# A change to a kernel

A Trainium2 kernel in raw Bass. Each change is traced through the code before it is run; then its result is given, and at the end why.

## The inputs

From the reference program:

~~~python
D_MODEL = 1024
BATCH = 1
SEQ = 512
DEPTH = 1
DEC_BATCH = 8
DEC_SEQ = 4
PAST_LEN = 2048
PAGE_SIZE = 128
HEAD_DIM = 64
HEADS_PER_GROUP = 8
DIL_GROUPS = ((128, 1), (512, 4), (2048, 16))
N_DIL = len(DIL_GROUPS)
N_ATTN_HEADS = N_DIL * HEADS_PER_GROUP
ATTN_WIDTH = N_ATTN_HEADS * HEAD_DIM
ATTN_OUT = HEADS_PER_GROUP * HEAD_DIM
ROT_DIM = HEAD_DIM // 4
ROPE_THETA = 500000.0
QUERY_BLOCK = 128
CONV_WIDTH = D_MODEL
CONV_K = 3
N_EXPERT_GROUPS = 4
EXPERTS_PER_GROUP = 4
TOP_K_IN_GROUP = 2
D_EXPERT = 512
RMS_EPS = 1e-6
IN_COLS = 3 * CONV_WIDTH + 3 * ATTN_WIDTH + 2 * D_MODEL
kernel_name = 'hybrid_conv_dilattn_hmoe_step'
~~~

The reference program's inputs, by name, type and shape:

~~~text
x_prompt: float32 [1, 512, 1024]
x_sample: float32 [8, 4, 1024]
cache_k1: float32 [1, 8, 128, 8, 64]
cache_v1: float32 [1, 8, 128, 8, 64]
cache_k2: float32 [1, 8, 512, 8, 64]
cache_v2: float32 [1, 8, 512, 8, 64]
cache_k3: float32 [1, 8, 2048, 8, 64]
cache_v3: float32 [1, 8, 2048, 8, 64]
state_conv: float32 [1, 8, 2, 1024]
c_prompt: float32 [1, 1024]
c_sample: float32 [8, 1024]
norm1_g: float32 [1, 1024]
norm2_g: float32 [1, 1024]
normf_g: float32 [1024]
w_ada: float32 [1, 1024, 6144]
b_ada: float32 [1, 6144]
w_in: float32 [1, 1024, 9728]
conv_w: float32 [1, 3, 1024]
w_conv_out: float32 [1, 1024, 1024]
w_attn_out: float32 [1, 512, 1024]
w_o: float32 [1, 1024, 1024]
w_rg: float32 [1, 1024, 4]
b_rg: float32 [1, 4]
w_re: float32 [1, 1024, 16]
b_re: float32 [1, 16]
w1: float32 [1, 4, 4, 1024, 512]
w3: float32 [1, 4, 4, 1024, 512]
w2: float32 [1, 4, 4, 512, 1024]
~~~

## The kernel

This version passes the check below. Parts that the changes do not touch are left out, as marked.

~~~python
from contextlib import ExitStack
import concourse.bass as bass
from concourse import mybir
F32 = mybir.dt.float32
F32R = mybir.dt.float32r
BF16 = mybir.dt.bfloat16
U16 = mybir.dt.uint16
I32 = mybir.dt.int32
ALU = mybir.AluOpType
ACT = mybir.ActivationFunctionType
AX = mybir.AxisListType
P = 128
D = 1024
KC = D // P
SEQ = 512
DEC_B, DEC_T = 8, 4
NS = DEC_B * DEC_T
NT = SEQ + NS
HALF = NT // 2
TILES = SEQ // P
# ... lines 21 to 23 left out
AC = HEADS * HD // P
WINDOWS = (128, 512, 2048)
SCALE = HD ** -0.5
EPS = 1e-6
NEG = -3.0e38
NE, DE = 16, 512
# ... lines 30 to 34 left out
TABLE = 32
# ... lines 36 to 43 left out
A0, C0 = B_P, B_P + A_P
D0 = C0 + C_P
# ... lines 46 to 54 stand in the diff
KEYS_P = SEQ + 2 * P
KEYS_S = 2 * SEQ + P + GROUPS * NS
ROT = 8
def _build(nc, x_prompt, x_sample, cache_k1, cache_v1, cache_k2, cache_v2, cache_k3, cache_v3,
# ... lines 59 to 70 left out
    class Region:
        def __init__(self, at):
            self.at = at
        def __call__(self, name, shape, dt=F32):
            n = 2 if dt in (BF16, U16) else 4
            for s in shape[1:]:
                n *= s
            t = nc.alloc_sbuf_tensor_at(name, shape, dt, offset=self.at)
            self.at += -(-n // 32) * 32
            assert self.at <= top, (name, self.at, top)
            return t
# ... lines 82 to 91 stand in the diff
    stat = keep("stat", [P, 8])
    rstd = keep("rstd", [P, 8])
# ... lines 94 to 102 stand in the diff
    wlo = keep("wlo", [P, RING, KC, P], F32R)
    c_region = keep.at
    QB = keep("QB", [P, GROUPS, AC, DEC_B, NS])
    kTn = keep("kTn", [P, GROUPS, AC, NS])
# ... lines 107 to 117 stand in the diff
    maskp = r("maskp", [P, TILES, KEYS_P], U16)
    qT = r("qT", [P, 2, GROUPS, NT])
    kT = r("kT", [P, 2, GROUPS, NT])
# ... lines 121 to 128 left out
    nb = r("nb", [P, 2])
# ... lines 130 to 183 left out
    toks = r("toks", [NS, 3, D])
    wr = r("wr", [P, KC, 20])
    tri = r("tri", [P, P])
    tri_b = r("tri_b", [P, P], BF16)
# ... lines 188 to 194 stand in the diff
    lgT = Region(sqj_at)("lgT", [20, 2, P])
    r = Region(h2_at)
    h2 = r("h2", [P, TILES + 1, D])
    lg_at = r.at
# ... lines 199 to 226 left out
    e2Lo = Region(e2_at)("e2Lo", [P, 2, FC, D], F32R)
    r = Region(h2_at)
    e2Hi = r("e2Hi", [P, FC, D], F32R)
    hidHi = r("hidHi", [P, FC, TS], F32R)
# ... lines 231 to 238 stand in the diff
    yb2 = r("yb2", [P, TILES + 1, D])
    junk3 = r("junk3", [P, D])
    psum = nc.alloc_psum_tensor("psum", [P, 8, 512], F32)
    BANK_S, BANK_PT, BANK_O, BANK_KV, BANK_MISC = 2, 4, 5, 6, 7
# ... lines 243 to 245 left out
    wada = w_ada[0].rearrange("(k p) n -> p k n", p=P)
# ... lines 247 to 253 left out
    w2_v = w2[0].rearrange("g e (k p) f -> (g e) p k f", p=P)
    xp_v = x_prompt[0].rearrange("(n b a) d -> a b n d", b=4, a=TILES)
# ... lines 256 to 261 stand in the diff
            g, kv = divmod(j, 3)
            col = COL_Q + GROUPS * AC * P * kv + AC * P * g + P * c
            return win[:, :, col:col + P]
        if m < C0:
            f, j = divmod(m - A0, 3)
            return win[:, :, D * j + P * f:D * j + P * f + P]
        assert m >= D0
        return wo[:, :, P * (m - D0):P * (m - D0) + P]
# ... lines 270 to 278 left out
    for g in (2, 1):
# ... lines 280 to 282 left out
        for b in range(DEC_B):
            for kv in range(1 if g == 2 else 2):
                for i in range(parts):
                    src = caches[g][kv][0, b, DEC_T + i * n:DEC_T + (i + 1) * n].rearrange("r h d -> (r h d)")
                    dst = sample_kv[g][kv][0, b, i * n:(i + 1) * n].rearrange("r h d -> (r h d)")
                    SHIFTS.append((dst.rearrange("(x y) -> x y", x=64), src.rearrange("(x y) -> x y", x=64)))
    for kv in range(2):
        src = caches[0][kv][0, :, DEC_T:].rearrange("b r h d -> b (r h d)")
        dst = sample_kv[0][kv][0, :, 0:WINDOWS[0] - DEC_T].rearrange("b r h d -> b (r h d)")
# ... lines 292 to 299 left out
        half, kv, j, g = kv_units[w]
# ... lines 301 to 319 left out
    with ExitStack() as ctx:
        def sem(name):
            return ctx.enter_context(nc.semaphore(name))
# ... lines 323 to 329 stand in the diff
        first_ev = sem("first_ev")
        ada_pe = sem("ada_pe")
        ada_ev = sem("ada_ev")
        mrow_done = sem("mrow_done")
        mT_pe = sem("mT_pe")
        sq_done = sem("sq_done")
        ms_done = sem("ms_done")
        sqrt_done = sem("sqrt_done")
# ... lines 338 to 344 stand in the diff
        dve_local = sem("dve_local")
        hi_done = sem("hi_done")
# ... lines 347 to 360 left out
        misc_ev = sem("misc_ev")
# ... lines 362 to 405 left out
        late_in = sem("late_in")
# ... lines 407 to 465 left out
        def misc_use(G, part):
            m = G // 2
# ... lines 468 to 475 stand in the diff
        def _(sp):
            sp.dma_start(ident[:, :], k_ident).then_inc(cst_in, 16)
            sp.dma_start(ctok[0:1, :], c_prompt).then_inc(cst_in, 16)
            sp.dma_start(ctok[1:9, :], c_sample).then_inc(cst_in, 16)
            sp.dma_start(rows[0:48, :], b_ada[0].rearrange("(c p) -> c p", p=P)).then_inc(cst_in, 16)
            sp.dma_start(rows[48:56, :], norm1_g[0].rearrange("(c p) -> c p", p=P)).then_inc(cst_in, 16)
# ... lines 482 to 511 stand in the diff
                else:
# ... lines 513 to 517 left out
                    sp.dma_start(zdst, zsrc.to_broadcast([TS, 2 * (n1 - n0), 512])).then_inc(xz_out, 16)
            for m in range(C0, C0 + RING):
                sp.wait_ge(lo_done, m - RING + 1)
                src, dst = branch_source(m - C0, slice(0, P))
                sp.dma_start(dst, src).then_inc(raw_in[m % RING], 16)
# ... lines 523 to 527 left out
            for w, (half, kv, j, g) in enumerate(kv_units):
# ... lines 529 to 535 left out
                src = cache_source(w)
                dst = kvr[:, w % RING, 0:kv_tiles(g) * 512]
                if g == 2:
                    dst = dst.rearrange("p (r n) -> p r n", n=512)
                sp.dma_start(dst, src).then_inc(kv_in[w % RING], 16)
            def shift_v3(b, j):
                n = (WINDOWS[2] - DEC_T) // 4
                src = cache_v3[0, b, DEC_T + j * n:DEC_T + (j + 1) * n].rearrange("b r h d -> (b r h d)")
                dst = v3_s[0, b, j * n:(j + 1) * n].rearrange("b r h d -> (b r h d)")
                sp.dma_start(dst.rearrange("(x y) -> x y", x=64), src.rearrange("(x y) -> x y", x=64))\
                    .then_inc(shift_out, 16)
            with sp.Fori(0, KC - 1) as f:
                for j in range(RING):
                    shift_v3(bass.ds(f, 1), j)
                    sp.wait_ge(lo_done, 4 * f + (C0 + j + 1))
                    src, dst = branch_source(j, bass.ds(f * P + P, P))
                    sp.dma_start(dst, src).then_inc(raw_in[j], 16)
            for m in range(D0, N_P):
                sp.wait_ge(lo_done, m - RING + 1)
                sp.dma_start(wraw[:, m % RING], piece_source(m)).then_inc(raw_in[m % RING], 16)
                if m == D0 + RING - 1:
                    sp.wait_ge(grp, 2 * D0)
                    sp.wait_ge(g_lo, 2 * KC)
                    for a in range(TILES):
                        for b in range(4):
                            sp.dma_start(x2[32 * b:32 * b + 32, a, :], xp_v[a, b]).then_inc(xr_in, 16)
                    sp.dma_start(x2[0:NS, TILES, :], xs_v).then_inc(xr_in, 16)
            sp.dma_start(tri[:, :], k_tri).then_inc(late_in, 16)
            sp.dma_start(cst[:, :], k_small).then_inc(late_in, 16)
            sp.dma_start(sel[:, :], k_sel).then_inc(late_in, 16)
            sp.dma_start(wr[:, :, 0:4], w_rg[0].rearrange("(k p) n -> p k n", p=P)).then_inc(late_in, 16)
            sp.dma_start(wr[:, :, 4:20], w_re[0].rearrange("(k p) n -> p k n", p=P)).then_inc(late_in, 16)
            sp.dma_start(br[:, 0:4], b_rg.to_broadcast([P, 4])).then_inc(late_in, 16)
            sp.dma_start(br[:, 4:20], b_re.to_broadcast([P, 16])).then_inc(late_in, 16)
            sp.dma_start(e1[:, 0], w1_v[0]).then_inc(e1_in[0], 16)
            sp.dma_start(e3[:, 0], w3_v[0]).then_inc(e3_in[0], 16)
            sp.dma_start(e1[:, 1], w1_v[1]).then_inc(e1_in[1], 16)
# ... lines 573 to 587 stand in the diff
            sp.wait_ge(h2_done, TILES + 1)
            sp.dma_start(tokt[:, 0, :], normf_g.rearrange("(a n) -> a n", a=1).to_broadcast([P, D])).then_inc(nf_in, 16)
# ... lines 590 to 593 left out
            with sp.Fori(1, pairs) as jp:
                for q in range(2):
                    e = sp.value_load(tab[0:1, bass.ds(2 * jp + q, 1)], min_val=0, max_val=NE - 1)
                    sp.wait_ge(a_pe, 2 * jp + (q - 1))
                    sp.dma_start(e1[:, q], w1_v[bass.ds(e, 1)].rearrange("e p k f -> (e p) k f")).then_inc(e1_in[q], 16)
                    sp.wait_ge(ab_pe, 2 * jp + (q + 1))
                    sp.dma_start(e3[:, q], w3_v[bass.ds(e, 1)].rearrange("e p k f -> (e p) k f")).then_inc(e3_in[q], 16)
# ... lines 601 to 619 left out
        def _(pe):
            pe.wait_ge(cst_in, 128)
            pe.transpose(psum[:, 0, 0:88], rows[:, :], ident[0:88, 0:88]).then_inc(first_T, 1)
            pe.wait_ge(silu_done, 1)
            for k in range(KC):
                mm = pe.transpose(psum[:, 1, 16 * k:16 * k + 9], ctok[:, P * k:P * k + P], ident[0:9, 0:9])
            mm.then_inc(first_T, 1)
# ... lines 627 to 667 stand in the diff
                mm.then_inc(grp, 1)
            def keys_values_T(G):
# ... lines 670 to 673 left out
                if kind(m) == "k":
# ... lines 675 to 677 left out
                    src = kT[:, c % 2, g, :]
                else:
# ... lines 680 to 682 left out
                    src = vf[:, :]
# ... lines 684 to 688 left out
                at = 0 if kind(m) == "k" else NS * g
# ... lines 690 to 740 left out
            for G in range(2 * C0):
                m, t = divmod(G, 2)
                if misc_use(G, 0):
# ... lines 744 to 762 stand in the diff
                mm = pe.transpose(psum[0:18, 6 + k // 4, P * (k % 4):P * (k % 4) + P], last2[:, k, :], ident[:, :])
# ... lines 764 to 838 left out
            with pe.Fori(0, KC) as f:
                for j in range(RING):
# ... lines 841 to 843 left out
                    xhi, xlo = ((ybHi, ybLo), (hHi, hLo), (oHi, oLo), (hHi, hLo))[j]
# ... lines 845 to 854 left out
            for m in range(D0, N_P):
# ... lines 856 to 861 left out
                if 1 <= f < 5:
# ... lines 863 to 865 left out
                    src, rows_n = (bcp, P) if f % 2 else (bcs, NS)
# ... lines 867 to 889 left out
            pe.wait_ge(late_in, 128)
# ... lines 891 to 902 left out
                    router_T(tt - 2)
# ... lines 904 to 915 stand in the diff
                for s in range(tt + 1):
                    kk = P if s < TILES else NS
                    pe.matmul(psum[0:n, 5, 16 * tt:16 * tt + 16], (ones_b if s < tt else tri_b)[0:kk, 0:n],
                              chosen[0:kk, s, :], start=(s == 0), stop=(s == tt))
            for s in range(TILES + 1):
                kk = P if s < TILES else NS
# ... lines 922 to 930 stand in the diff
                        mm = pe.matmul(psum[0:rows_n, banks[n], :], sel[:, cols], gate2[:, 512 * n:512 * n + 512],
# ... lines 932 to 935 left out
            pe.sem_inc(ab_pe, 2)
            pe.sem_inc(ye_pe, 4)
            pe.sem_inc(xgT_pe, 1)
# ... lines 939 to 946 left out
            with pe.Fori(0, pairs) as jp:
                for q in range(2):
# ... lines 949 to 962 left out
                    for n in range(2):
# ... lines 964 to 972 left out
                                               start=(part == 0 and fc == 0), stop=(part == 2 and fc == FC - 1))
# ... lines 974 to 979 stand in the diff
            act.wait_ge(x_in, 16 * (4 * TILES + 1))
            for tt in range(TILES + 1):
                n = P if tt < TILES else NS
                if tt:
                    act.wait_ge(sq_done, tt)
                act.activation(junk[0:n, :], xt[0:n, tt, :], ACT.Square,
                               accum_out=stat[0:n, tt:tt + 1]).then_inc(sq_done, 1)
            act.wait_ge(ms_done, 1)
            act.activation(rstd[:, :], stat[:, :], ACT.Sqrt).then_inc(sqrt_done, 1)
            act.wait_ge(rec_done, 1)
# ... lines 990 to 996 stand in the diff
                    act.wait_ge(grp, pe_groups)
# ... lines 998 to 1022 stand in the diff
                    if m + LEAD < C0:
                        split_hi_at(m + LEAD)
                    if 2 <= m < B_P + 2 and kind(m - 2) == "v":
# ... lines 1026 to 1031 left out
                        act.activation(Vt[:, c % 2, :, g, :], psum[:, BANK_KV, :].rearrange("p (a n) -> p a n", n=P),
                                       ACT.Copy).then_inc(vt_ev, 1)
# ... lines 1034 to 1052 left out
                if kind(m) in "qkvu":
                    act.wait_ge(grp, G + 1)
                    if kind(m) in "qk":
# ... lines 1056 to 1058 left out
                        dst = rb[:, t, :]
                    elif kind(m) == "v":
                        if m >= 3:
                            act.wait_ge(kn_pe, 2 * (m // 3))
                        dst = vf[:, HALF * t:HALF * t + HALF]
                    else:
# ... lines 1065 to 1067 left out
                        dst = u_sb[:, t, :]
# ... lines 1069 to 1118 left out
            for tt in range(TILES + 1):
# ... lines 1120 to 1123 left out
                src = psum[:, 2 * (tt % 2):2 * (tt % 2) + 2, :].rearrange("p b (k n) -> p (b k) n", n=P)
# ... lines 1125 to 1134 left out
            with act.Fori(0, pairs) as jp:
                for q in range(2):
# ... lines 1137 to 1150 left out
                    act.dma_start(y_rows[bass.ds((2 * jp + q) * TS, TS), :], yev[:, q, :]).then_inc(ye_out[q], 16)
            def first_choice(tt):
                n = P if tt < TILES else NS
                act.wait_ge(yg_in[tt], 32)
                act.activation(ya[0:n, tt], ya[0:n, tt], ACT.Copy, scale=cw[0:n, 0, tt:tt + 1]).then_inc(ya_done, 1)
            first_choice(0)
            for tt in range(TILES + 2):
                if tt:
# ... lines 1159 to 1163 left out
                    act.activation(junk3[0:n, :], x2[0:n, a, :], ACT.Square,
                                   accum_out=stat[0:n, a:a + 1]).then_inc(f_sq, 1)
                if tt < TILES:
                    first_choice(tt + 1)
                if tt:
                    act.wait_ge(ms_done, a + 3)
                    act.activation(rstd[0:n, a:a + 1], stat[0:n, a:a + 1], ACT.Sqrt).then_inc(sqrt_done, 1)
                    act.wait_ge(rec_done, a + 3)
                    act.activation(x2[0:n, a, :], x2[0:n, a, :], ACT.Copy, scale=rstd[0:n, a:a + 1]).then_inc(xn_done, 1)
        @block.vector
        def _(dve):
            local = [0]
            def own(ins):
                local[0] += 1
# ... lines 1178 to 1189 stand in the diff
            dve.wait_ge(first_ev, 3)
            def split_lo(slot, count):
# ... lines 1192 to 1251 stand in the diff
                g, kv = divmod(j, 3)
                R = 4 * (m // 3) + 2 * kv + t
# ... lines 1254 to 1258 left out
                dve.tensor_tensor((kT if kv else qT)[:, c % 2, g, HALF * t:HALF * t + HALF], t1[:, t, :],
                                  shb[:, t, :], ALU.add).then_inc(rope_done, 1)
# ... lines 1261 to 1291 left out
            for G in range(2 * C0):
# ... lines 1293 to 1314 left out
                if t == 0:
# ... lines 1316 to 1322 left out
                    if u:
# ... lines 1324 to 1331 left out
                        dve.tensor_tensor_reduce(out=pr[:, s], in0=score[:, 0:KEYS_P], in1=maskp[:, a].bitcast(BF16),
                                                 scale=1.0, scalar=NEG, op0=ALU.add, op1=ALU.max,
                                                 accum_out=nmx[:, s:s + 1]).then_inc(s_mx, 1)
                        dve.wait_ge(s_mx, n + 1)
                        dve.tensor_scalar(nb[:, s:s + 1], nmx[:, s:s + 1], -SCALE, None, ALU.mult).then_inc(s_nb, 1)
                else:
                    u = unit_at(step)
                    if u:
# ... lines 1340 to 1342 left out
                        dve.tensor_scalar(pr[:, s], pr[:, s], ri[:, s:s + 1], None, ALU.mult).then_inc(p_done, 1)
                    u = unit_at(step - 1)
                    if u:
                        dve.wait_ge(ptb_pe, u[0] + 1)
                        if u[0] >= 1:
# ... lines 1348 to 1363 stand in the diff
                    R = 4 * (m // 3) + 2 * (m % 3) + t
                    dve.wait_ge(bank_free[t], m + 1)
# ... lines 1366 to 1414 left out
            for half in range(2):
# ... lines 1416 to 1429 left out
                for hh in range(2):
                    part = slice(HD * hh, HD * hh + HD)
                    src = psum[part, 4, 0:P].rearrange("p (k j n) -> p k j n", k=AC, j=4)[:, :, :, 4 * hh:4 * hh + 4]
# ... lines 1433 to 1583 left out
            dve.sem_inc(slot_done, 1)
            shape = [1, TABLE, NE]
# ... lines 1586 to 1592 left out
            own(dve.tensor_tensor(eidf[:, 32:32 + more], ends[0:1, 4, NE - 1:NE].to_broadcast([1, more]),
                                  cst[0:1, 16:16 + more], ALU.is_gt))
            own(dve.tensor_reduce(eidf[:, 47:48], eidf[:, 32:32 + more], AX.X, ALU.add))
# ... lines 1596 to 1605 stand in the diff
            dve.wait_ge(rt_act, 2)
            own(dve.tensor_scalar(rs1[:, 1], rs1[:, 0], 1.0, None, ALU.add))
            own(dve.reciprocal(rs1[:, 2], rs1[:, 1]))
            own(dve.tensor_tensor(cw[:, 0], rs1[:, 6], rs1[:, 2], ALU.mult))
            own(dve.tensor_tensor(cw[:, 1], cw[:, 0], rs1[:, 0], ALU.mult))
            pairs = dve.value_load(tab[0:1, TABLE:TABLE + 1], min_val=NE // 2, max_val=MAX_PAIRS)
            dve.sem_inc(hid_done, 2)
            dve.sem_inc(ye_ev1, 1)
# ... lines 1614 to 1771 left out
def _constants():
# ... lines 1773 to 1799 left out
    for half in range(2):
# ... lines 1801 to 1806 left out
        own = (new // DEC_T)[None, :] == 4 * half + j[:, None]
# ... lines 1808 to 1810 left out
    small = np.zeros((P, 96), np.float32)
    small[:, 0:4] = [4, 3, 2, 1]
    small[:, 8:8 + COUNT_STEPS] = TS * np.arange(1, COUNT_STEPS + 1)
    small[:, 16:32] = 2 * np.arange(16)
    small[:, 32:32 + TABLE] = np.arange(TABLE) - NE
# ... lines 1816 to 1824 stand in the diff
    }
# ... lines 1826 to 1836 left out
    for i, shape in enumerate(_OUTS):
# ... lines 1838 to 1841 left out
~~~

## The check

Each version is built for the chip and then run in the instruction-level simulator with its race detector on. The run must end, and the outputs must be finite and agree with the reference within bounds. A version can fail by a data race, a semaphore race, a deadlock, NaN or inf, wrong values, a read of memory that it has not written, or a refusal by the build. The simulator fills memory that was never written with NaN and refuses most reads of bytes that still belong to an earlier tile. The race detector takes semaphore waits and drains, with what follows from them, as order. Queue order serves between TensorE's matmuls and transposes, except in the row-tile case below; on another engine it does not order a compute instruction's write after an earlier compute instruction's read, whatever the distance. It also counts as data races, when nothing orders them, two engines on one PSUM bank and 32-partition quadrant, reads included; two matmuls from different row tiles of one tiling mode into one bank and quadrant; and two Pool instructions in which different Q7 cores both read or both write the same 16 partitions, the cores being counted from each operand's start partition. A wait on an engine's compute instruction covers its earlier compute instructions. Most reads of SBUF or PSUM bytes last written under another tensor's name are refused, padding included.

## Change 1, to the kernel above

~~~diff
--- before.py
+++ after.py
@@ -46,9 +46,11 @@
 N_P = D0 + D_P
 RING = 4
 LEAD = 3
-ADA_FIRST = 2 * KC
-ADA_MID = 5 * KC
-ADA_ALL = 6 * KC
+BLOCK = 512
+ADA_FIRST = (0, 2, 1, 3)
+ADA_MID = (4, 5, 6, 7, 8, 9)
+ADA_LAST = (10, 11)
+ADA_AT = {5 * i + 3: nb for i, nb in enumerate(ADA_MID)}
 SLOTS_B = 2 * 9
 STEPS = 9
 UNITS = 2 * TILES
@@ -82,10 +84,11 @@
     keep = Region(base)
     ident = keep("ident", [P, P])
     small = keep("small", [P, 96])
-    cT = keep("cT", [P, KC, 9])
+    fold = keep("fold", [P, 32])
+    cT = keep("cT", [P, KC, 32])
     stT = keep("stT", [P, KC, 2 * DEC_B])
-    modT = keep("modT", [P, ADA_MID, 9])
-    mrow = keep("mrow", [9, 2, 2 * P])
+    modT = keep("modT", [P, 5 * KC, 9])
+    mrow = keep("mrow", [P, BLOCK])
     A1 = keep("A1", [P, KC, 9])
     A2 = keep("A2", [P, KC, 9])
     last2 = keep("last2", [P, KC, 2 + 2 * DEC_B])
@@ -94,9 +97,10 @@
     oT_at = keep.at
     oT = keep("oT", [P, AC, NT])
     yb_at = keep.at
-    adar = Region(yb_at)("adar", [P, RING, KC, P])
+    adar = Region(yb_at)("adar", [P, RING, 2, BLOCK])
     yb = keep("yb", [P, KC, NT])
     hHi = keep("hHi", [P, KC, NT], F32R)
+    hraw = Region(keep.at)("hraw", [P, KC, NT])
     hLo = keep("hLo", [P, KC, NT], F32R)
     wraw = keep("wraw", [P, RING, KC, P])
     whi = keep("whi", [P, RING, KC, P], F32R)
@@ -107,11 +111,12 @@
     Vn = keep("Vn", [GROUPS * NS, AC, P])
     r = Region(keep.at)
     xt = r("xt", [P, TILES + 1, D])
-    hraw = r("hraw", [P, 2, KC, P])
     junk = r("junk", [P, D])
     ctok = r("ctok", [9, D])
     sttok = r("sttok", [2 * DEC_B, D])
     rows = r("rows", [88, P])
+    adarB = r("adarB", [P, RING, 2, BLOCK])
+    xT = r("xT", [P, KC, NT])
     r = Region(keep.at)
     ropec = r("ropec", [P, NT])
     ropes = r("ropes", [P, NT])
@@ -188,7 +193,7 @@
     ones_b = r("ones_b", [P, P], BF16)
     br = r("br", [P, 20])
     cst = r("cst", [P, 96])
-    sel = r("sel", [9, P + NS])
+    sel = r("sel", [P, P + NS])
     sqp = r("sqp", [P, TILES + 1, KC])
     sqj_at = r.at
     sqj = r("sqj", [P, TILES + 1, P], BF16)
@@ -231,8 +236,8 @@
     assert r.at <= lg_at
     r = Region(h2T_at)
     h2T = r("h2T", [P, 2, KC, P])
-    gate2 = r("gate2", [9, D])
-    adar2 = r("adar2", [P, RING, KC, P])
+    gate2 = r("gate2", [P, D])
+    adar2 = r("adar2", [P, RING, 2, BLOCK])
     assert r.at <= x2_at
     r = Region(oT_at)
     ya = r("ya", [P, TILES + 1, D])
@@ -256,6 +261,8 @@
     yp_v = y_prompt[0].rearrange("(n b a) d -> a b n d", b=4, a=TILES)
     xs_v = x_sample.rearrange("b q d -> (b q) d")
     ys_v = y_sample.rearrange("b q d -> (b q) d")
+    def ada_source(nb, j):
+        return wada[:, 2 * j:2 * j + 2, BLOCK * nb:BLOCK * nb + BLOCK]
     def piece_source(m):
         if m < A0:
             c, j = divmod(m, 9)
@@ -323,7 +330,10 @@
         cst_in = sem("cst_in")
         x_in = sem("x_in")
         rope_in = sem("rope_in")
-        ada_in = [sem(f"ada_in{k}") for k in range(RING)]
+        ada_in = [sem("ada_in0"), sem("ada_in1")]
+        a1_done = sem("a1_done")
+        xT_ev = [sem("xT_ev0"), sem("xT_ev1")]
+        hsam_done = sem("hsam_done")
         raw_in = [sem(f"raw_in{k}") for k in range(RING)]
         silu_done = sem("silu_done")
         first_T = sem("first_T")
@@ -338,7 +348,6 @@
         xn_done = sem("xn_done")
         xT_pe = sem("xT_pe")
         rec_done = sem("rec_done")
-        hraw_act = sem("hraw_act")
         hraw_done = sem("hraw_done")
         hhi_done = sem("hhi_done")
         hlo_done = sem("hlo_done")
@@ -468,8 +477,8 @@
             if part == 0:
                 return G % 2 == 0 and 2 <= m < B_P + 2 and kind(m - 2) in "kv"
             if part == 1:
-                return G % 2 == 1 and m < ADA_MID - ADA_FIRST
-            return G % 2 == 0 and 1 <= m <= ADA_MID - ADA_FIRST
+                return G % 2 == 1 and m in ADA_AT
+            return G % 2 == 0 and m - 1 in ADA_AT
         MISC = {(G, q): misc_before(G, q) for G in range(2 * C0) for q in range(3) if misc_use(G, q)}
         MISC_ALL = len(MISC)
         @block.sync
@@ -482,30 +491,30 @@
             sp.dma_start(rows[56:64, :], norm2_g[0].rearrange("(c p) -> c p", p=P)).then_inc(cst_in, 16)
             sp.dma_start(rows[64:88, :], conv_w[0].rearrange("j (c p) -> (j c) p", p=P)).then_inc(cst_in, 16)
             sp.dma_start(sttok[:, :], state_conv[0].rearrange("b r d -> (b r) d")).then_inc(cst_in, 16)
-            for k in range(RING):
-                sp.dma_start(adar[:, k], wada[:, :, P * k:P * k + P]).then_inc(ada_in[k], 16)
-            for a in range(TILES):
-                for b in range(4):
-                    sp.dma_start(xt[32 * b:32 * b + 32, a, :], xp_v[a, b]).then_inc(x_in, 16)
-            sp.dma_start(xt[0:NS, TILES, :], xs_v).then_inc(x_in, 16)
-            with sp.Fori(1, ADA_FIRST // RING) as i:
-                for k in range(RING):
-                    sp.wait_ge(ada_pe, 4 * i + (k - 3))
-                    sp.dma_start(adar[:, k], wada[:, :, bass.ds((4 * i + k) * P, P)]).then_inc(ada_in[k], 16)
+            for i, nb in enumerate(ADA_FIRST):
+                if i == 2:
+                    for m in range(RING):
+                        sp.dma_start(wraw[:, m], piece_source(m)).then_inc(raw_in[m], 16)
+                if i >= 2:
+                    sp.wait_ge(ada_pe, i - 1)
+                for j in range(RING):
+                    sp.dma_start((adar, adarB)[i % 2][:, j], ada_source(nb, j))\
+                        .then_inc(ada_in[i % 2], 16)
             for m in range(C0):
                 if m == RING:
-                    sp.wait_ge(hlo_done, TILES + 1)
+                    sp.wait_ge(hlo_done, KC)
                     sp.wait_ge(first_ev, 3)
                     sp.dma_start(ropec[:, :], k_ropec).then_inc(rope_in, 16)
                     sp.dma_start(ropes[:, :], k_ropes).then_inc(rope_in, 16)
                     sp.dma_start(maskp[:, :, :], k_maskp).then_inc(rope_in, 16)
                 if m >= RING:
                     sp.wait_ge(lo_done, m - RING + 1)
-                sp.dma_start(wraw[:, m % RING], piece_source(m)).then_inc(raw_in[m % RING], 16)
-                if m < ADA_MID - ADA_FIRST:
-                    n = ADA_FIRST + m
-                    sp.wait_ge(ada_pe, n - RING + 1)
-                    sp.dma_start(adar[:, n % RING], wada[:, :, P * n:P * n + P]).then_inc(ada_in[n % RING], 16)
+                    sp.dma_start(wraw[:, m % RING], piece_source(m)).then_inc(raw_in[m % RING], 16)
+                if m + 2 in ADA_AT:
+                    nb = ADA_AT[m + 2]
+                    sp.wait_ge(ada_pe, nb)
+                    for j in range(RING):
+                        sp.dma_start(adar[:, j], ada_source(nb, j)).then_inc(ada_in[0], 16)
                 if m < SHIFTS_AB:
                     dst, src = SHIFTS[m]
                     sp.dma_start(dst, src).then_inc(shift_out, 16)
@@ -573,15 +582,15 @@
             for j in range(RING):
                 shift_v3(slice(KC - 1, KC), j)
             sp.wait_ge(grp, 2 * N_P)
-            sp.dma_start(gate2[:, :], b_ada[0:1, 5 * D:6 * D].to_broadcast([9, D])).then_inc(late_in, 16)
-            for n in range(ADA_MID, ADA_MID + RING):
-                sp.dma_start(adar2[:, n % RING], wada[:, :, P * n:P * n + P]).then_inc(ada_in[n % RING], 16)
+            sp.dma_start(gate2[0:NS, :], b_ada[0:1, 5 * D:6 * D].to_broadcast([NS, D])).then_inc(late_in, 16)
+            for j in range(RING):
+                sp.dma_start(adar2[:, j], ada_source(ADA_LAST[0], j)).then_inc(ada_in[0], 16)
             sp.dma_start(e2[:, 0], w2_v[0]).then_inc(e2_in[0], 16)
             sp.dma_start(e3[:, 1], w3_v[1]).then_inc(e3_in[1], 16)
             sp.dma_start(e2[:, 1], w2_v[1]).then_inc(e2_in[1], 16)
-            for n in range(ADA_MID + RING, ADA_ALL):
-                sp.wait_ge(ada_pe, n - RING + 1)
-                sp.dma_start(adar2[:, n % RING], wada[:, :, P * n:P * n + P]).then_inc(ada_in[n % RING], 16)
+            sp.wait_ge(ada_pe, ADA_LAST[0] + 1)
+            for j in range(RING):
+                sp.dma_start(adar2[:, j], ada_source(ADA_LAST[1], j)).then_inc(ada_in[0], 16)
             sp.wait_ge(disp_out, 160)
             sp.dma_start(xg[:, 0, :], x_rows[0:TS, :]).then_inc(xg_in[0], 16)
             sp.dma_start(xg[:, 1, :], x_rows[TS:2 * TS, :]).then_inc(xg_in[1], 16)
@@ -627,41 +636,50 @@
             for k in range(KC):
                 mm = pe.transpose(psum[:, 2, 16 * k:16 * k + 16], sttok[:, P * k:P * k + P], ident[0:16, 0:16])
             mm.then_inc(first_T, 1)
-            def modulation(slot, out, ring=adar):
-                for k in range(KC):
-                    mm = pe.matmul(out, cT[:, k, :], ring[:, slot, k, :], start=(k == 0), stop=(k == KC - 1))
+            def modulation(bank, ring):
+                for kk in range(2):
+                    for j in range(RING):
+                        mm = pe.matmul(psum[NS * j:NS * j + NS, bank, :], cT[:, 2 * j + kk, :], ring[:, j, kk, :],
+                                       start=(kk == 0), stop=(kk == 1))
                 mm.then_inc(ada_pe, 1)
-            def modulation_T(src, out):
-                return pe.transpose(out, src, ident[0:9, 0:9])
+            def modulation_T(bank):
+                for c in range(RING):
+                    mm = pe.matmul(psum[:, bank, 16 * c:16 * c + 9], mrow[:, P * c:P * c + P], fold[:, 0:9],
+                                   start=True, stop=True)
+                mm.then_inc(mT_pe, 1)
+            def first_modulation(i):
+                pe.wait_ge(ada_in[i % 2], 64 * (i // 2 + 1))
+                if i >= 2:
+                    pe.wait_ge(mrow_done, i - 1)
+                modulation(4 + i % 2, (adar, adarB)[i % 2])
+                pe.wait_ge(mrow_done, i + 1)
+                if i >= 2:
+                    pe.wait_ge(ada_ev, i - 1)
+                modulation_T(6 + i % 2)
             pe.wait_ge(first_ev, 3)
-            with pe.Fori(0, ADA_FIRST // RING) as i:
-                for k in range(RING):
-                    pe.wait_ge(ada_in[k], 16 * i + 16)
-                    if k % 2 == 0:
-                        pe.wait_ge(mrow_done, 2 * i + (k // 2 + 1))
-                    modulation(k, psum[0:9, 4 + k // 2, P * (k % 2):P * (k % 2) + P])
-                for h in range(2):
-                    pe.wait_ge(mrow_done, 2 * i + (h + 3))
-                    pe.wait_ge(ada_ev, 2 * i + (h + 1))
-                    for k in range(2):
-                        mm = pe.matmul(psum[:, 6 + h, 16 * k:16 * k + 9], mrow[:, h, P * k:P * k + P], ident[0:9, 0:9],
-                                       start=True, stop=True)
-                    mm.then_inc(mT_pe, 1)
+            for i in range(2):
+                first_modulation(i)
             for tt in range(TILES + 1):
                 n = P if tt < TILES else NS
                 pe.wait_ge(xn_done, tt + 1)
                 if tt >= 2:
-                    pe.wait_ge(hraw_done, tt - 1)
-                    pe.wait_ge(hraw_act, min(tt - 1, TILES))
+                    pe.wait_ge(xT_ev[0], tt - 1)
+                    pe.wait_ge(xT_ev[1], tt - 1)
                 for k in range(KC):
                     mm = pe.transpose(psum[:, 2 * (tt % 2) + k // 4, P * (k % 4):P * (k % 4) + n],
                                       xt[0:n, tt, P * k:P * k + P], ident[0:n, 0:n])
                 mm.then_inc(xT_pe, 1)
-            def project(m, slot, xhi, xlo, t, k_n=KC, free=None):
+            for i in range(2, 4):
+                first_modulation(i)
+            pe.wait_ge(xT_ev[0], TILES + 1)
+            pe.wait_ge(xT_ev[1], TILES + 1)
+            def project(m, slot, xhi, xlo, t, k_n=KC, free=None, fresh=False):
                 if free is not None:
                     pe.wait_ge(bank_free[t], free)
                 cols = slice(HALF * t, HALF * t + HALF)
                 for k in range(k_n):
+                    if fresh:
+                        pe.wait_ge(hlo_done, k + 1)
                     for n, (w, x) in enumerate(((whi, xhi), (wlo, xhi), (whi, xlo))):
                         mm = pe.matmul(psum[:, t, 0:HALF], w[:, slot, k, :], x[:, k, cols],
                                        start=(k == 0 and n == 0), stop=(k == k_n - 1 and n == 2))
@@ -744,19 +762,16 @@
                     keys_values_T(G)
                 attend(G)
                 if misc_use(G, 1):
-                    n = ADA_FIRST + m
                     if MISC[G, 1] > 0:
                         pe.wait_ge(misc_ev, MISC[G, 1])
-                    pe.wait_ge(ada_in[n % RING], 16 * (n // RING + 1))
-                    modulation(n % RING, psum[0:9, BANK_MISC, 0:P])
+                    pe.wait_ge(ada_in[0], 64 * (ADA_AT[m] - 1))
+                    modulation(BANK_MISC, adar)
                 if misc_use(G, 2):
                     pe.wait_ge(misc_ev, MISC[G, 2])
-                    modulation_T(mrow[:, m % 2, 0:P], psum[:, BANK_MISC, 0:9]).then_inc(mT_pe, 1)
+                    modulation_T(BANK_MISC)
                 if t == 0:
                     pe.wait_ge(lo_done, m + 1)
-                if G == 0:
-                    pe.wait_ge(hlo_done, TILES + 1)
-                project(m, m % RING, hHi, hLo, t, free=m if m >= 1 else None)
+                project(m, m % RING, hHi, hLo, t, free=m if m >= 1 else None, fresh=G == 0)
             pe.wait_ge(cu_done, 2 * KC)
             pe.wait_ge(misc_ev, MISC_ALL)
             for k in range(KC):
@@ -904,12 +919,10 @@
             router(TILES)
             router_T(TILES - 1)
             router_T(TILES)
-            def last_gate_rows(n):
-                pe.wait_ge(ada_in[n % RING], 16 * (n // RING + 1))
-                at = n - ADA_MID
-                modulation(n % RING, psum[0:9, 2 + at // 4, P * (at % 4):P * (at % 4) + P], adar2)
-            for n in range(ADA_MID, ADA_MID + 3):
-                last_gate_rows(n)
+            def last_gate_rows(nb):
+                pe.wait_ge(ada_in[0], 64 * (nb - 1))
+                modulation(2 + nb - ADA_LAST[0], adar2)
+            last_gate_rows(ADA_LAST[0])
             pe.wait_ge(oh_done, 1)
             for tt in range(TILES + 1):
                 n = P if tt < TILES else NS
@@ -922,9 +935,8 @@
                 mm = pe.matmul(psum[:, 6, 0:16], ones_b[0:kk, :], chosen[0:kk, s, :],
                                start=(s == 0), stop=(s == TILES))
             mm.then_inc(pos_pe, 1)
-            for n in range(ADA_MID + 3, ADA_ALL):
-                last_gate_rows(n)
-            pe.wait_ge(mrow_done, 3 + ADA_FIRST // 2)
+            last_gate_rows(ADA_LAST[1])
+            pe.wait_ge(mrow_done, len(ADA_FIRST) + 3)
             def last_gate():
                 for banks, cols, rows_n in (((6, 7), slice(0, P), P), ((3, 5), slice(P, P + NS), NS)):
                     for n in range(2):
@@ -974,6 +986,10 @@
                         mm.then_inc(ye_pe, 1)
         @block.scalar
         def _(act):
+            for a in range(TILES):
+                for b in range(4):
+                    act.dma_start(xt[32 * b:32 * b + 32, a, :], xp_v[a, b]).then_inc(x_in, 16)
+            act.dma_start(xt[0:NS, TILES, :], xs_v).then_inc(x_in, 16)
             act.wait_ge(cst_in, 128)
             act.activation(ctok[:, :], ctok[:, :], ACT.Silu).then_inc(silu_done, 1)
             act.wait_ge(first_ev, 1)
@@ -990,7 +1006,6 @@
             for tt in range(TILES + 1):
                 n = P if tt < TILES else NS
                 act.activation(xt[0:n, tt, :], xt[0:n, tt, :], ACT.Copy, scale=rstd[0:n, tt:tt + 1]).then_inc(xn_done, 1)
-            act.wait_ge(rec_done, 2)
             def split_hi(m, slot, count, pe_groups):
                 act.wait_ge(raw_in[slot], count)
                 if pe_groups is not None:
@@ -998,25 +1013,26 @@
                 act.activation(whi[:, slot], wraw[:, slot], ACT.Copy).then_inc(hi_done, 1)
             def split_hi_at(m):
                 split_hi(m, m % RING, 16 * (m // RING + 1), 2 * (m - RING + 1) if m >= RING else None)
-            def modulate(tt):
-                if tt < TILES:
-                    act.wait_ge(xT_pe, tt + 1)
-                    if tt >= 2:
-                        act.wait_ge(hlo_done, tt - 1)
-                    for k in range(KC // 2, KC):
-                        ins = act.activation(hraw[:, tt % 2, k, :],
-                                             psum[:, 2 * (tt % 2) + 1, P * (k % 4):P * (k % 4) + P], ACT.Identity,
-                                             bias=modT[:, k, 0:1], scale=A1[:, k, 0:1])
-                    ins.then_inc(hraw_act, 1)
-            modulate(0)
             for tt in range(TILES + 1):
                 n = P if tt < TILES else NS
-                modulate(tt + 1)
-                act.wait_ge(hraw_act, min(tt + 1, TILES))
-                act.wait_ge(hraw_done, tt + 1)
-                act.activation(hHi[:, :, P * tt:P * tt + n], hraw[:, tt % 2, :, 0:n], ACT.Copy).then_inc(hhi_done, 1)
-                if 1 <= tt <= LEAD:
-                    split_hi_at(tt - 1)
+                act.wait_ge(xT_pe, tt + 1)
+                act.activation(xT[:, 4:8, P * tt:P * tt + n],
+                               psum[:, 2 * (tt % 2) + 1, :].rearrange("p (k n) -> p k n", n=P)[:, :, 0:n],
+                               ACT.Copy).then_inc(xT_ev[1], 1)
+            split_hi_at(0)
+            for half in range(2):
+                act.wait_ge(a1_done, half + 1)
+                act.wait_ge(xT_ev[0], TILES + 1)
+                act.wait_ge(xT_ev[1], TILES + 1)
+                for k in range(4 * half, 4 * half + 4):
+                    act.activation(hHi[:, k, 0:SEQ], xT[:, k, 0:SEQ], ACT.Identity,
+                                   bias=modT[:, k, 0:1], scale=A1[:, k, 0:1]).then_inc(hhi_done, 1)
+                act.wait_ge(hsam_done, half + 1)
+                act.activation(hHi[:, 4 * half:4 * half + 4, SEQ:NT], hraw[:, 4 * half:4 * half + 4, SEQ:NT],
+                               ACT.Copy).then_inc(hhi_done, 1)
+                if half == 0:
+                    for m in range(1, LEAD):
+                        split_hi_at(m)
             for G in range(2 * C0):
                 m, t = divmod(G, 2)
                 if t == 0:
@@ -1178,12 +1194,13 @@
                 ins.then_inc(dve_local, 1)
                 dve.wait_ge(dve_local, local[0])
             own(dve.memset(stat[:, :], 1.0))
-            dve.sem_inc(ada_ev, 2)
-            dve.sem_inc(mrow_done, 2)
+            own(dve.memset(cT[:, :, :], 0.0))
+            dve.wait_ge(cst_in, 128)
+            own(dve.tensor_reduce(fold[:, :], ident[:, :].rearrange("p (j i) -> p i j", j=RING), AX.X, ALU.add))
             dve.wait_ge(first_T, 1)
             dve.tensor_copy(small[:, 0:88], psum[:, 0, 0:88]).then_inc(first_ev, 1)
             dve.wait_ge(first_T, 2)
-            dve.tensor_copy(cT[:, :, :], psum[:, 1, 0:128].rearrange("p (k n) -> p k n", n=16)[:, :, 0:9])\
+            dve.tensor_copy(cT[:, :, 0:9], psum[:, 1, 0:128].rearrange("p (k n) -> p k n", n=16)[:, :, 0:9])\
                .then_inc(first_ev, 1)
             dve.wait_ge(first_T, 3)
             dve.tensor_copy(stT[:, :, :], psum[:, 2, 0:128].rearrange("p (k n) -> p k n", n=16)).then_inc(first_ev, 1)
@@ -1192,60 +1209,63 @@
                 dve.wait_ge(hi_done, count)
                 dve.tensor_tensor(wlo[:, slot], wraw[:, slot], whi[:, slot].bitcast(F32), ALU.subtract)\
                    .then_inc(lo_done, 1)
-            for i in range(ADA_FIRST // RING):
-                for h in range(2):
-                    dve.wait_ge(ada_pe, 4 * i + 2 * h + 2)
-                    dve.tensor_copy(mrow[:, h, :], psum[0:9, 4 + h, 0:2 * P]).then_inc(mrow_done, 1)
-                for h in range(2):
-                    dve.wait_ge(mT_pe, 2 * i + h + 1)
-                    n = 4 * i + 2 * h
-                    dve.tensor_tensor(modT[:, n:n + 2, :],
-                                      psum[:, 6 + h, 0:32].rearrange("p (k n) -> p k n", n=16)[:, :, 0:9],
-                                      small[:, n:n + 2].unsqueeze(2).to_broadcast([P, 2, 9]),
-                                      ALU.add).then_inc(ada_ev, 1)
-                if i == 0:
-                    dve.wait_ge(sq_done, TILES + 1)
-                    dve.tensor_scalar(stat[:, :], stat[:, :], 1.0 / D, EPS, ALU.mult, ALU.add).then_inc(ms_done, 1)
-                    dve.wait_ge(sqrt_done, 1)
-                    dve.reciprocal(rstd[:, :], rstd[:, :]).then_inc(rec_done, 1)
-            dve.wait_ge(ada_ev, 2 + ADA_FIRST // 2)
-            own(dve.tensor_scalar(A1[:, :, :], modT[:, KC:2 * KC, :], 1.0, None, ALU.add))
-            own(dve.tensor_tensor(A1[:, :, :], A1[:, :, :], small[:, 48:56].unsqueeze(2).to_broadcast([P, KC, 9]),
-                                  ALU.mult))
-            dve.sem_inc(rec_done, 1)
-            def modulate(tt):
-                if tt > TILES:
-                    return
-                s = tt % 2
+            def modulation_rows(i, bank):
+                dve.wait_ge(ada_pe, i + 1)
+                if i >= 1:
+                    dve.wait_ge(mT_pe, i)
+                dve.tensor_copy(mrow[:, :], psum[:, bank, :]).then_inc(mrow_done, 1)
+            def modulation_columns(i, blk, bank):
+                dve.wait_ge(mT_pe, i + 1)
+                return dve.tensor_tensor(modT[:, 4 * blk:4 * blk + 4, :],
+                                         psum[:, bank, 0:64].rearrange("p (k n) -> p k n", n=16)[:, :, 0:9],
+                                         small[:, 4 * blk:4 * blk + 4].unsqueeze(2).to_broadcast([P, 4, 9]), ALU.add)
+            def first_modulation(i):
+                modulation_rows(i, 4 + i % 2)
+                modulation_columns(i, ADA_FIRST[i], 6 + i % 2).then_inc(ada_ev, 1)
+            def modulate(half):
+                ks = slice(4 * half, 4 * half + 4)
+                dve.wait_ge(ada_ev, 2 * half + 2)
+                own(dve.tensor_scalar(A1[:, ks, :], modT[:, KC + 4 * half:KC + 4 * half + 4, :], 1.0, None, ALU.add))
+                dve.tensor_tensor(A1[:, ks, :], A1[:, ks, :],
+                                  small[:, 48 + 4 * half:52 + 4 * half].unsqueeze(2).to_broadcast([P, 4, 9]),
+                                  ALU.mult).then_inc(a1_done, 1)
+                dve.wait_ge(a1_done, half + 1)
+                dve.wait_ge(xT_ev[0], TILES + 1)
+                dve.wait_ge(xT_ev[1], TILES + 1)
+                src = xT[:, ks, SEQ:NT].rearrange("p k (b q) -> p k b q", q=DEC_T)
+                dst = hraw[:, ks, SEQ:NT].rearrange("p k (b q) -> p k b q", q=DEC_T)
+                shape = [P, 4, DEC_B, DEC_T]
+                own(dve.tensor_tensor(dst, src, A1[:, ks, 1:9].unsqueeze(3).to_broadcast(shape), ALU.mult))
+                dve.tensor_tensor(dst, dst, modT[:, ks, 1:9].unsqueeze(3).to_broadcast(shape), ALU.add)\
+                   .then_inc(hsam_done, 1)
+                for k in range(4 * half, 4 * half + 4):
+                    dve.tensor_scalar(hraw[:, k, 0:SEQ], xT[:, k, 0:SEQ], A1[:, k, 0:1], modT[:, k, 0:1],
+                                      ALU.mult, ALU.add).then_inc(hraw_done, 1)
+                dve.wait_ge(hsam_done, half + 1)
+                dve.wait_ge(hhi_done, 5 * half + 5)
+                for k in range(4 * half, 4 * half + 4):
+                    dve.wait_ge(hraw_done, k + 1)
+                    dve.tensor_tensor(hLo[:, k, :], hraw[:, k, :], hHi[:, k, :].bitcast(F32), ALU.subtract)\
+                       .then_inc(hlo_done, 1)
+            for i in range(2):
+                first_modulation(i)
+            dve.wait_ge(sq_done, TILES + 1)
+            dve.tensor_scalar(stat[:, :], stat[:, :], 1.0 / D, EPS, ALU.mult, ALU.add).then_inc(ms_done, 1)
+            dve.wait_ge(sqrt_done, 1)
+            dve.reciprocal(rstd[:, :], rstd[:, :]).then_inc(rec_done, 1)
+            for tt in range(TILES + 1):
+                n = P if tt < TILES else NS
                 dve.wait_ge(xT_pe, tt + 1)
-                if tt >= 2:
-                    dve.wait_ge(hlo_done, tt - 1)
-                if tt < TILES:
-                    for k in range(KC // 2):
-                        ins = dve.tensor_scalar(hraw[:, s, k, :], psum[:, 2 * s, P * k:P * k + P],
-                                                A1[:, k, 0:1], modT[:, k, 0:1], ALU.mult, ALU.add)
-                    ins.then_inc(hraw_done, 1)
-                else:
-                    for k in range(0, KC, 4):
-                        src = psum[:, 2 * s + k // 4, :].rearrange("p (k n) -> p k n", n=P)[:, :, 0:NS]\
-                            .rearrange("p k (b q) -> p k b q", q=DEC_T)
-                        dst = hraw[:, s, k:k + 4, 0:NS].rearrange("p k (b q) -> p k b q", q=DEC_T)
-                        shape = [P, 4, DEC_B, DEC_T]
-                        own(dve.tensor_tensor(dst, src, A1[:, k:k + 4, 1:9].unsqueeze(3).to_broadcast(shape), ALU.mult))
-                        own(dve.tensor_tensor(dst, dst, modT[:, k:k + 4, 1:9].unsqueeze(3).to_broadcast(shape),
-                                              ALU.add))
-                    dve.sem_inc(hraw_done, 1)
+                dve.tensor_copy(xT[:, 0:4, P * tt:P * tt + n],
+                                psum[:, 2 * (tt % 2), :].rearrange("p (k n) -> p k n", n=P)[:, :, 0:n])\
+                   .then_inc(xT_ev[0], 1)
+            split_lo(0, 1)
             modulate(0)
-            for tt in range(TILES + 1):
-                s, n = tt % 2, P if tt < TILES else NS
-                modulate(tt + 1)
-                dve.wait_ge(hraw_done, tt + 1)
-                dve.wait_ge(hraw_act, min(tt + 1, TILES))
-                dve.wait_ge(hhi_done, tt + 1)
-                dve.tensor_tensor(hLo[:, :, P * tt:P * tt + n], hraw[:, s, :, 0:n],
-                                  hHi[:, :, P * tt:P * tt + n].bitcast(F32), ALU.subtract).then_inc(hlo_done, 1)
-                if 1 <= tt <= LEAD:
-                    split_lo((tt - 1) % RING, tt)
+            for i in range(2, 4):
+                first_modulation(i)
+            for m in range(1, LEAD):
+                split_lo(m, m + 1)
+            modulate(1)
             def rope_add(G):
                 m, t = divmod(G, 2)
                 c, j = divmod(m, 9)
@@ -1348,16 +1368,13 @@
                             dve.wait_ge(pvb_pe, u[0])
                         dve.tensor_copy(pTb[:, :], psum[:, BANK_PT, 0:3 * P]).then_inc(ptb_ev, 1)
                     if misc_use(G, 1):
-                        n = ADA_FIRST + m
-                        dve.wait_ge(ada_pe, n + 1)
-                        if m >= 2:
-                            dve.wait_ge(mT_pe, ADA_FIRST // 2 + m - 1)
-                        dve.tensor_copy(mrow[:, (m + 1) % 2, 0:P], psum[0:9, BANK_MISC, 0:P]).then_inc(misc_ev, 1)
+                        blk = ADA_AT[m]
+                        dve.wait_ge(ada_pe, blk + 1)
+                        dve.wait_ge(mT_pe, blk)
+                        dve.tensor_copy(mrow[:, :], psum[:, BANK_MISC, :]).then_inc(misc_ev, 1)
                 if misc_use(G, 2):
-                    n = ADA_FIRST + m - 1
-                    dve.wait_ge(mT_pe, ADA_FIRST // 2 + m)
-                    dve.tensor_scalar(modT[:, n, :], psum[:, BANK_MISC, 0:9], small[:, n:n + 1], None,
-                                      ALU.add).then_inc(misc_ev, 1)
+                    blk = ADA_AT[m - 1]
+                    modulation_columns(blk, blk, BANK_MISC).then_inc(misc_ev, 1)
                 if G >= 1 and kind((G - 1) // 2) in "qk":
                     rope_add(G - 1)
                 if kind(m) in "qk":
@@ -1596,10 +1613,12 @@
             own(dve.tensor_scalar(eidf[:, 47:48], eidf[:, 47:48], float(NE // 2), None, ALU.add))
             own(dve.tensor_copy(tab[:, TABLE:TABLE + 1], eidf[:, 47:48]))
             dve.sem_inc(tab_done, 1)
-            dve.wait_ge(ada_pe, ADA_ALL)
+            dve.wait_ge(ada_pe, 12)
             dve.wait_ge(late_in, 128)
-            dve.tensor_tensor(gate2[:, :], psum[0:9, 2:4, :].rearrange("p b n -> p (b n)"), gate2[:, :], ALU.add)\
-               .then_inc(mrow_done, 1)
+            rows4 = psum[:, 2:4, :].rearrange("p b n -> p (b n)")
+            dve.tensor_tensor(gate2[0:NS, :], rows4[0:NS, :], gate2[0:NS, :], ALU.add).then_inc(mrow_done, 1)
+            dve.tensor_copy(gate2[NS:2 * NS, :], rows4[NS:2 * NS, :]).then_inc(mrow_done, 1)
+            dve.tensor_copy(gate2[2 * NS:P, :], rows4[2 * NS:P, :]).then_inc(mrow_done, 1)
             dve.wait_ge(rt_act, 1)
             own(dve.tensor_reduce(rs1[:, 5], rt[:, 1], AX.X, ALU.add))
             own(dve.reciprocal(rs1[:, 6], rs1[:, 5]))
@@ -1816,9 +1835,10 @@
     small[:, 64:64 + NE] = NE - 1 - np.arange(NE)
     small[:, 80:80 + NE] = np.arange(NE)
     bf = lambda a: (np.ascontiguousarray(a).view(np.uint32) >> 16).astype(np.uint16)
-    sel = np.zeros((9, P + NS), np.float32)
-    sel[0, 0:P] = 1
-    sel[1 + np.arange(NS) // DEC_T, P + np.arange(NS)] = 1
+    sel = np.zeros((P, P + NS), np.float32)
+    for j in range(RING):
+        sel[NS * j, 0:P] = 1
+        sel[NS * j + 1 + np.arange(NS) // DEC_T, P + np.arange(NS)] = 1
     return {
         "k_ident": np.eye(P, dtype=np.float32), "k_tri": np.triu(np.ones((P, P), np.float32), 1), "k_sel": sel,
         "k_small": small, "k_ropec": ropec, "k_ropes": ropes, "k_maskp": bf(maskp), "k_masks": bf(masks),
~~~

### Trace

1. The hunks in order.
 - Constants: BLOCK = 512, ADA_FIRST = (0,2,1,3), ADA_AT for blocks 4 to 9, ADA_LAST = (10,11).
 - Buffers: `fold` is new, `cT` widens to 32 columns, `mrow` becomes [P,512]; `adar`, `adarB`, `adar2` are [P,4,2,512]; `hraw` aliases `hLo`; `xT` is new; `sel` and `gate2` get 128 partitions.
 - Semaphores: `ada_in` shrinks to two; `a1_done`, `xT_ev`, `hsam_done` are new; `hraw_act` goes.
 - Sync: block loads, early `wraw` loads, new waits.
 - PE: modulation on four column tiles into banks 4/5, BANK_MISC and 2/3, `modulation_T` into banks 6/7 and BANK_MISC; `fresh` waits.
 - ACT: issues the `xt` loads, evacuates half of `xT`, writes `hHi`; `act.wait_ge(rec_done, 2)` goes.
 - DVE: fold, new modulation helpers, `modulate(half)`; `dve.sem_inc(rec_done, 1)` and the initial increments of `ada_ev` and `mrow_done` go.
 - Tail: gate rows, `ada_pe` 12, the `sel` constant.

2. Arithmetic of the modulation. Tile j takes k = 2j and 2j+1, writes partitions 32j to 32j+31, with start at kk=0 and stop at kk=1. Do the four open groups in one bank clear each other? The Trainium skill's PSUM page states that groups in different quadrants of one bank are independent, so no. `fold[p,i]` sums ident over j and is 1 where p mod 32 = i, so `mrow.T @ fold[:,0:9]` adds the four partial rows. `cT` columns 9 to 31 come from the memset, which `own` completes before the copy and before `first_ev` 3. All 128 rows of `mrow` are therefore written.

3. First modulations, semaphores by hand.
 - i=0: `ada_in[0]` 64, bank 4, `ada_pe` 1, DVE copies, `mrow_done` 1, PE transposes into bank 6, `mT_pe` 1, `ada_ev` 1.
 - i=1: `ada_in[1]` 64, bank 5; DVE waits `mT_pe` 1 before overwriting `mrow`.
 - i=2: Sync waits `ada_pe` 1 to refill `adar`; PE waits `ada_in[0]` 128, `mrow_done` 1 and `ada_ev` 1.
 - i=3: `ada_pe` 2, `ada_in[1]` 128, `mrow_done` 2, `ada_ev` 2.
 Every reuse has its wait, and the removed initial increments match the new thresholds.

4. Does the early order lock? Sync loads pieces 0 to 3 and blocks 1 and 3, then waits only on `ada_pe` 4 at m=1. PE needs `xn_done`, fed by ACT's own `xt` loads and by the DVE statistics after two modulations. PE also needs `xT_ev`, which both evacuators raise. DVE then runs `split_lo(0, 1)`, satisfied by ACT's `split_hi_at(0)`. No cycle appears.

5. `xT` and h. Tile 0 puts banks 0 and 1 out through DVE and ACT respectively; tile 2 reuses them after `xT_ev` 1 on both; tile 4 after 3. Projection into banks 0/1 follows both counts at 5. For half 0, `a1_done` 1 covers `A1` and the earlier `modT`. ACT makes four increments plus one, so `hhi_done` is 5; half 1 reaches 10. DVE waits 5 and 10 before writing `hLo`.

6. Does the `hraw`/`hLo` alias read bytes under the wrong name? Each `hraw[:, k, :]` is fully written (samples, then 0:512), waited through `hsam_done` and `hraw_done`, and read once; the same instruction writes `hLo[:, k, :]` at identical addresses. ACT's sample read precedes it by `hhi_done`. PE reads `hLo` after `hlo_done` k+1. This closes.

7. Region reuse: rope loads wait `hlo_done` 8. That implies `hhi_done` 10 and `ada_ev` 4, so `xT` and `adarB` are finished. `keep` grows by 128 + 736 = 864 bytes before the later regions; the total depends on omitted allocations and cannot be formed.

8. Middle blocks. ADA_AT is {3:4, 8:5, 13:6, 18:7, 23:8, 28:9}.
 - First: Sync at m=1 waits `ada_pe` 4; PE at m=3 waits `ada_in[0]` 192; DVE waits `ada_pe` 5 and `mT_pe` 4; at m=4 the columns wait `mT_pe` 5.
 - Middle: block 6 waits 320.
 - Last: block 9 at m=28 waits 512.
 The BANK_MISC order rests on MISC, rebuilt from the changed `misc_use`. `adar` is done well before the convolution pieces, so `yb` is not overrun on the printed lines.

9. Tail. Blocks 10 and 11 wait 576 and 640; `ada_pe` ends at 4+6+2 = 12. `late_in` still gets eight loads, 128. `gate2` is written as 0:32, 32:64 and 64:128; `mrow_done` becomes 4+3 = 7, which is PE's threshold. Bias enters quadrant 0 only, and `sel` repeats its ones per quadrant. The sum is right.

10. The removed `dve.sem_inc(rec_done, 1)`: does anything later count it? Before, the opening gave 1 from `dve.reciprocal(rstd...)` and 1 from this increment, total 2. Now it gives 1. The final ACT loop is unchanged and still says `act.wait_ge(rec_done, a + 3)`, then scales `x2` by `rstd[0:n, a:a + 1]`.

11. The final DVE lines are omitted, but the passing version bounds them. At a=0, ACT needed `rec_done` 3, and the reciprocal of column 0 had to be the increment reaching 3. Had 3 been reached earlier, ACT would have read `rstd` unordered with DVE, a race in a version that passes. So the count just before it was 2, both from the opening. The same omitted increments now start from 1, and the column 0 reciprocal brings only 2.

12. Could a later column's reciprocal supply the third? ACT at tt=1 has issued the square of token tile 0 and then blocks on `rec_done` 3. The square of tile 1, with `f_sq` 2, and the next `Sqrt` lie after that wait in ACT's stream. DVE's next reciprocal needs that column's `Sqrt`. ACT waits for DVE and DVE for ACT. `ms_done` keeps its opening count of 1, so its own `a + 3` still holds; only `rec_done` shifted.

13. Weighing: the modulation, alias and gate counts close, and the space total remains unformed. The lost `rec_done` increment, against the unchanged `a + 3`, should stop ACT in the final normalisation on every schedule. The inference leans on the omitted DVE increments being unchanged. The forecast is a hang.

Verdict before the run: it deadlocks (chance of passing: 9 in 100).

### Result

The version deadlocked.

~~~text
DeadlockException: Deadlock detected!
simulate(): machine quiescent with 13 timeline(s) still parked — deadlock:
  Core 0: DVE waits for ACT, ACT waits for DVE.
  The program has branches, so an instruction said to be still to come may never run.
  Core 0: DVE is stuck at I-10335 (TensorScalarPtr, kernel.py:1683): f_sq (Sem248) is 1 and must be >= 2. ACT I-8198 (Activation, kernel.py:1180) would add 1, but comes 2 instructions after I-8195, where ACT is stuck; 3 more instructions would add to it.
  Core 0: ACT is stuck at I-8195 (Activation, kernel.py:1188): rec_done (Sem125) is 2 and must be >= 3. DVE I-10339 (Reciprocal, kernel.py:1689) would add 1, but comes 3 instructions after I-10335,
~~~

## Trying a fix

Steps 10 to 12 found it: ACT's `rec_done` is 2 against 3 at a = 0, and DVE's `f_sq` is 1 against 2. This repair supplies the increment dropped from the opening. Restoring it keeps every left-out count as in the passing version; lowering `a + 3` would not.

~~~diff
--- before.py
+++ after.py
@@ -1267,4 +1267,5 @@
                 split_lo(m, m + 1)
             modulate(1)
+            dve.sem_inc(rec_done, 1)
             def rope_add(G):
                 m, t = divmod(G, 2)
~~~

The opening again ends at 2, and the reciprocal of column 0 brings 3. The new increment cannot release ACT's wait for 1 early: DVE has passed `xT_pe`, which follows `xn_done` and hence that wait. It uses no memory. The run had already gone through the modulations, attention and experts, so the main risk is wrong values, or a race reported only at the end, in the new modulation or gate paths. A pass is likely. Chance of passing: 85 in 100.

The patched version passed the check.

The run confirms that the restored increment ends the deadlock and that the rest of the change passes with it; the patched version was not run on a chip. The patch cures the fault: it restores one dropped line, with no new wait. Lowering ACT's `a + 3` to `a + 2` would be the other place to mend. That the opening count matters to left-out lines was the try's precaution.

## Why change 1 failed

The rule comes from the code: an absolute threshold must match the increments that remain below it. Before change 1 the opening raised `rec_done` by `dve.reciprocal(rstd[:, :], rstd[:, :])` and by `dve.sem_inc(rec_done, 1)`, which made `a + 3` exact. A chip would likely hang as well, since the Trainium skill's page on debugging hangs lists unsatisfiable semaphore waits as a usual cause; not run.

The trace in hindsight. The forecast of a hang was right. Step 10 decided it by counting the opening increments, and steps 11 and 12 carried that to the mutual wait.

Step 6 is false in "read once": the sample columns of `hraw` are read by the in-place add, by ACT's copy to `hHi` and by the subtraction, three reads. Its conclusion stands, since `hsam_done` and `hhi_done` order the first two before `hLo` is written, and the third is made by the very instruction that writes `hLo`.

Step 11 rested on left-out DVE lines; the run bears out its count. Step 8 rested on the left-out `misc_before`, and step 7 left the space total unformed. The patched version adds one increment and passes, so the check accepts the rest of the change with it, space and `BANK_MISC` order included.

To carry over. When a change removes a semaphore increment, with or without its nearest wait, recount every later absolute threshold on that semaphore, in every queue and in unchanged code too.
